# A change to a kernel

A Trainium2 kernel in raw Bass. Each change is traced through the code before it is run; then its result is given, and at the end why.

## The inputs

From the reference program:

~~~python
D_MODEL = 2048
BATCH = 1
SEQ = 256
DEPTH = 1
N_HEADS = 8
HEAD_DIM = 128
ATTN_DIM = N_HEADS * HEAD_DIM
IDX_HEADS = 16
IDX_DIM = 64
TOPK_MAX = 256
Q_BLOCK = 128
NUM_BUCKETS = 32
MAX_DISTANCE = 128
CONV_CH = 1024
CONV_WIDTH = 31
D_FF = 5632
FFN_RES_WEIGHT = 0.5
EPS = 1e-6
IN_SPLITS = (ATTN_DIM,
             ATTN_DIM,
             ATTN_DIM,
             IDX_HEADS * IDX_DIM,
             IDX_DIM,
             IDX_HEADS,
             2 * CONV_CH,
             2 * D_MODEL)
IN_DIM = int(sum(IN_SPLITS))
IN_OFFSETS = tuple(int(o) for o in np.cumsum(IN_SPLITS)[:-1])
kernel_name = "hybrid_dsa_conformer_gated_macaron"
_drawn_inputs = setup_inputs
def setup_inputs(seed: int = 0) -> dict:
    key = jax.random.key(seed)
    ks = iter(jax.random.split(key, 32))
    f32 = jnp.float32
    def w(shape, fan_in):
        return jax.random.normal(next(ks), (DEPTH,) + shape, f32) * fan_in ** -0.5
    def gain(n):
        return 1.0 + 0.05 * jax.random.normal(next(ks), (DEPTH, n), f32)
    def small(n, s=0.02):
        return s * jax.random.normal(next(ks), (DEPTH, n), f32)
    x = jax.random.normal(next(ks), (BATCH, SEQ, D_MODEL), f32)
    rel_bias = 0.5 * jax.random.normal(next(ks), (NUM_BUCKETS, N_HEADS), f32)
    return {
        "x": x,
        "rel_bias": rel_bias,
        "ffn1_pre_g": gain(D_MODEL),
        "ffn1_wg": w((D_MODEL, D_FF), D_MODEL),
        "ffn1_wu": w((D_MODEL, D_FF), D_MODEL),
        "ffn1_wd": w((D_FF, D_MODEL), D_FF),
        "ffn1_post_g": gain(D_MODEL),
        "mix_pre_g": gain(D_MODEL),
        "w_in": w((D_MODEL, IN_DIM), D_MODEL),
        "b_gate": small(2 * D_MODEL, 0.1),
        "w_o": w((ATTN_DIM, D_MODEL), ATTN_DIM),
        "conv_dw": w((CONV_WIDTH, CONV_CH), CONV_WIDTH),
        "conv_dw_b": small(CONV_CH),
        "conv_ln_g": gain(CONV_CH),
        "conv_ln_b": small(CONV_CH),
        "w_pw2": w((CONV_CH, D_MODEL), CONV_CH),
        "w_out": w((D_MODEL, D_MODEL), D_MODEL),
        "mix_post_g": gain(D_MODEL),
        "ffn2_pre_g": gain(D_MODEL),
        "ffn2_wg": w((D_MODEL, D_FF), D_MODEL),
        "ffn2_wu": w((D_MODEL, D_FF), D_MODEL),
        "ffn2_wd": w((D_FF, D_MODEL), D_FF),
        "ffn2_post_g": gain(D_MODEL),
    }
def setup_inputs(seed=0):
    import zlib
    import numpy as np
    out = dict(_drawn_inputs(seed))
    spreads = {}
    factors = {'conv_ln_b': 4.273, 'ffn2_post_g': 3.581}
    for name, (base, spread) in spreads.items():
        noise = np.random.default_rng([zlib.crc32(name.encode()), seed]).standard_normal(out[name].shape)
        drawn = base * np.exp(spread * noise) if base else spread * noise
        out[name] = __import__('jax').numpy.asarray(drawn.astype(out[name].dtype))
    for name, factor in factors.items():
        out[name] = (out[name] * factor).astype(out[name].dtype)
    return out
~~~

## The kernel

This version passes the check below. Parts that the changes do not touch are left out, as marked.

~~~python
import numpy as np
import concourse.bass as bass
from concourse import mybir
from contextlib import ExitStack
P = 128
D = 2048
SEQ = 256
TT = SEQ // P
KT = D // P
FF = 5632
FT = FF // P
CW = 512
EPS = 1e-6
HEADS, HD = 8, 128
IH, IDIM = 16, 64
CONV = 1024
CT = CONV // P
TAPS = 31
PAD = TAPS - 1
TOPK = 64
BUCKETS = 32
RING = 4
SK = 2
BLK = D // CW
KB = CW // P
NH = 2 * BLK
HW = CW // 2
# ... lines 28 to 38 left out
UP_CHUNKS = FF // CW
UP_SLABS = 2 * KT // SK
DOWN_SLABS = FT // SK
FFN_LEFT = [2, 2]
FFN_SLABS = UP_CHUNKS * UP_SLABS + BLK * DOWN_SLABS
def mix_chunks():
    plan = [("a0", 8, 0), ("gt0", 8, 1), ("kiwi", 4, None), ("a1", 8, 0), ("gt1", 8, 1)]
    plan += [(f"qk{i}", 8, i % 2) for i in range(6)]
    plan += [(f"v{i}", 8, i) for i in range(2)]
    plan += [(f"gc{i}", 8, i % 2) for i in range(BLK)]
# ... lines 49 to 55 stand in the diff
        at += slabs
        if buf is not None:
            freed[buf] += 1
    return table, at, freed
MIX, MIX_END, MIX_FREED = mix_chunks()
SEVEN = (1, 3, 5, 6)
SUMMED = UP_CHUNKS - 1
DOWN_SEVEN = (9, 11, 13, 15, 17, 19)
PLAIN = [q for q in range(DOWN_SLABS) if q not in DOWN_SEVEN]
FRONT = PLAIN[:1] + [q for two in zip(PLAIN[1:], DOWN_SEVEN) for q in two]
REST = [q for q in PLAIN if q not in FRONT]
HALF_SLABS = 2 * DOWN_SLABS
REST2, REST3 = HALF_SLABS + 2 * len(FRONT), HALF_SLABS + 2 * len(FRONT) + len(REST)
CONVERT = {0: (0,), 1: (1,), 2: (2,), 3: (3, 4), 4: (5,), 5: (6,), 6: (7,), 7: (8,), 8: (9,), 10: (10,)}
# ... lines 70 to 75 stand in the diff
M1, M5, M6, M7 = range(4)
C11, C21, C12, C22 = range(4)
S5, S6, S3, S7 = range(4)
P_SUM, R_SUM, Z_SUM = range(3)
def build(nc, x, rel_bias, f1_wg, f1_wu, f1_wd, f1_post, w_in, b_gate, w_o, conv_dw,
          w_pw2, w_out, mix_post, f2_wg, f2_wu, f2_wd, f2_post,
# ... lines 82 to 85 left out
    with ctx:
        at = [nc.sbuf_base + (-nc.sbuf_base) % 64]
        WORD = 2048
        def sb(name, shape, dt=f32, over=None):
            size = 4 * int(np.prod(shape[1:]))
            size += -size % 32
            off = at[0] if over is None else over
            if over is None:
                at[0] += size
            return nc.alloc_sbuf_tensor_at(name, shape, dt, offset=off), off
        ident, _ = sb("ident", [P, P])
        mean_w, _ = sb("mean_w", [P, P])
        vec, _ = sb("vec", [P, 80])
        fsq, _ = sb("fsq", [P, TT, BLK])
        stat, _ = sb("stat", [P, 56])
        minus_half, _ = sb("minus_half", [P, 1])
        at[0] += -at[0] % WORD
        wsum, _ = sb("wsum", [P, 3, CW])
        wsum_hi, _ = sb("wsum_hi", [P, 3, CW], f32r)
        res, _ = sb("res", [P, TT, D])
        act_hi, o_act = sb("act_hi", [P, NH, TT, 2, P], f32r)
        act_lo, _ = sb("act_lo", [P, NH, TT, 2, P], f32r)
        fout, _ = sb("fout", [P, NH, TT, HW], over=o_act)
        raw, _ = sb("raw", [P, RING, SK * CW])
        whi, _ = sb("whi", [P, RING, SK * CW], f32r)
        wlo, _ = sb("wlo", [P, RING, SK * CW], f32r)
# ... lines 112 to 114 left out
        h_f, _ = sb("h_f", [P, FT, SEQ], over=o_hlo)
        gpost, o_gpost = sb("gpost", [P, D])
# ... lines 117 to 119 left out
        junk, _ = sb("junk", [P, D], over=o_nat)
        bgate, o_bgate = sb("bgate", [P, 2, CW])
        assert o_bgate == o_sg + 4 * TT * CW
        comb, _ = sb("comb", [P, 4, CW], over=o_sg)
        down_wsum_lo, _ = sb("down_wsum_lo", [P, 3, CW], f32r, over=o_nat - 4 * CW)
        o_dsum = o_act + 4 * TT * 2 * CW
        down_hi, _ = sb("down_hi", [P, len(DOWN_SEVEN), 4, P], f32r, over=o_dsum)
        o_dlo = o_dsum + 16 * P * len(DOWN_SEVEN)
        down_lo, _ = sb("down_lo", [P, len(DOWN_SEVEN), 4, P], f32r, over=o_dlo)
        down_sum, _ = sb("down_sum", [P, len(DOWN_SEVEN), 4, P], over=o_dlo)
        assert o_dlo + 16 * P * len(DOWN_SEVEN) <= o_act + 8 * KT * SEQ
        small, _ = sb("small", [P, TT, NSMALL])
        dwt, _ = sb("dwt", [P, CT, TAPS])
        assert at[0] <= nc.sbuf_usable_end, at[0]
        x_t, _ = sb("x_t", [P, NH, TT, 2, P], over=h_end - 4 * KT * SEQ)
        at[0] = o_h
        asum_hi, _ = sb("asum_hi", [P, len(SEVEN), 4, P], f32r)
        asum_lo, o_asum_lo = sb("asum_lo", [P, len(SEVEN), 4, P], f32r)
        asum, _ = sb("asum", [P, len(SEVEN), 4, P], over=o_asum_lo)
        afull, _ = sb("afull", [P, TT, 2, P])
        wsum_lo, _ = sb("wsum_lo", [P, 3, CW], f32r)
        raw_deep, _ = sb("raw_deep", [P, DEEP - RING, SK * CW])
        assert at[0] <= o_hlo, at[0]
        at[0] = o_h
        conv_in, o_cin = sb("conv_in", [P, CT, PAD + SEQ])
        at[0] += -at[0] % 512
        conv_out, o_cout = sb("conv_out", [P, CT, SEQ])
        qi_t, o_qi = sb("qi_t", [P, IH // 2, SEQ])
        ki_t, _ = sb("ki_t", [P, 2, SEQ])
        q_t, o_q = sb("q_t", [P, HEADS, SEQ])
        k_t, _ = sb("k_t", [P, HEADS, SEQ])
        v_n, _ = sb("v_n", [P, TT, HEADS * HD])
        bias, _ = sb("bias", [P, HEADS, SPAN])
        gconv, o_gconv = sb("gconv", [P, BLK, TT, CW])
        score, o_score = sb("score", [P, SPAN])
        work, o_work = sb("work", [P, SPAN])
        addmask, _ = sb("addmask", [P, SPAN])
        p_t, o_pt = sb("p_t", [P, 2, SPAN])
        rel_rows, _ = sb("rel_rows", [HEADS, RELS])
        assert at[0] <= h_end, at[0]
        squares, _ = sb("squares", [P, CT, SEQ], over=o_cin)
        conv_hi, _ = sb("conv_hi", [P, CT, SEQ], f32r, over=o_cin)
        conv_lo, _ = sb("conv_lo", [P, CT, SEQ], f32r, over=o_cout)
        attn_hi, _ = sb("attn_hi", [P, HEADS, SEQ], f32r, over=o_qi)
# ... lines 164 to 169 stand in the diff
        chan, _ = sb("chan", [P, 2, SEQ], over=o_pt + 4 * SEQ)
        ki_pad, _ = sb("ki_pad", [P, TT, 2, P], over=o_pt)
        small_t, _ = sb("small_t", [NSMALL, SEQ], over=o_pt + 4 * TT * 2 * P)
        dw_rows, _ = sb("dw_rows", [TAPS, CONV], over=o_gconv)
        onehot, _ = sb("onehot", [BUCKETS, RELS + 1], over=o_gconv + 4096)
        relb, _ = sb("relb", [BUCKETS, HEADS], over=o_gconv + 4096 + 4 * (RELS + 1))
        banks = ctx.enter_context(nc.psum_tensor("banks", [P, 8, CW], f32))
        acc = banks[:].rearrange("p (b t) n -> p b t n", t=TT)
        msc = banks[:, 4:8, :]
        blocks = msc.rearrange("p b (c t) -> p (b c) t", t=SEQ)
# ... lines 180 to 184 left out
        def k_tile(operand, kt, t):
            if operand is act_hi or operand is act_lo:
                return operand[:, kt // 2, t, kt % 2, :]
            return operand[:, kt, t * P:(t + 1) * P]
        def sem(name):
            return ctx.enter_context(nc.semaphore(name))
        raw_full = [sem(f"raw_full{i}") for i in range(DEEP)]
        hi_ready, lo_ready, mm_done = sem("hi_ready"), sem("lo_ready"), sem("mm_done")
        acc_free = [sem("acc_free0"), sem("acc_free1"), sem("acc_free2")]
        x_full = [sem(f"x_full{b}") for b in range(BLK)]
        xt_full = [sem(f"xt_full{h}") for h in range(NH)]
        first_tile = sem("first_tile")
        consts_ready, vec_loaded = sem("consts_ready"), sem("vec_loaded")
        res_ready, act_psum, acthi_ready, actlo_ready = sem("res_ready"), sem("act_psum"), sem("acthi_ready"), sem("actlo_ready")
        squared, tile0_done = sem("squared"), sem("tile0_done")
        ssq_ready, root_asked, root_ready = sem("ssq_ready"), sem("root_asked"), sem("root_ready")
        h_psum, hf_ready, hhi_ready, hlo_ready = sem("h_psum"), sem("hf_ready"), sem("hhi_ready"), sem("hlo_ready")
        asum_ready, asumhi_ready, asumlo_ready = sem("asum_ready"), sem("asumhi_ready"), sem("asumlo_ready")
        wsum_ready, wsumhi_ready, wsumlo_ready, wsum_used = (
# ... lines 204 to 209 stand in the diff
        dve_step = sem("dve_step")
        zeros_ready, mixrows_full = sem("zeros_ready"), sem("mixrows_full")
        tr_psum, tr_evicted = sem("tr_psum"), sem("tr_evicted")
        kiwi_evicted = sem("kiwi_evicted")
        glu_ready = sem("glu_ready")
        bias_out, bias_full = sem("bias_out"), sem("bias_full")
        conv_tap = sem("conv_tap")
        ln_psum, ln_centred, ln_squares, ln_scaled, convf_ready, convhi_ready, convlo_ready = (
            sem("ln_psum"), sem("ln_centred"), sem("ln_squares"), sem("ln_scaled"), sem("convf_ready"),
            sem("convhi_ready"), sem("convlo_ready"))
        ln_var, ln_std = sem("ln_var"), sem("ln_std")
        chan_summed = sem("chan_summed")
        dots_ready, relu_ready, score_added, score_masked, sel_ready, mask_ready = (
            sem("dots_ready"), sem("relu_ready"), sem("score_added"), sem("score_masked"),
            sem("sel_ready"), sem("mask_ready"))
        logit_psum, max_ready, exp_ready, prob_ready, pt_psum, pt_ready, pv_psum, athi_ready, atlo_ready = (
            sem("logit_psum"), sem("max_ready"), sem("exp_ready"), sem("prob_ready"), sem("pt_psum"),
            sem("pt_ready"), sem("pv_psum"), sem("athi_ready"), sem("atlo_ready"))
        bgate_full, gate_ready = [sem("bgate_full0"), sem("bgate_full1")], sem("gate_ready")
        mixed_ready, mixed_psum, mixhi_ready, mixlo_ready = sem("mixed_ready"), sem("mixed_psum"), sem("mixhi_ready"), sem("mixlo_ready")
# ... lines 230 to 236 left out
        PRE = [0, KT, 2 * KT]
        DWB, LNG, LNB = 3 * KT, 3 * KT + CT, 3 * KT + 2 * CT
        NVEC = 3 * KT + 3 * CT
        RSTD, RPOST, TMP, MX, NMX, RSUM, RINV, MAX8 = 0, 2, 4, 8, 12, 16, 20, 32
        ffn_base = [0, MIX_END]
        freed0 = [[0, 0], MIX_FREED]
        LAST = [(FFN_SLABS, 1, BLK - 1), (MIX_END, MIX["out3"][2], BLK - 1), (MIX_END + FFN_SLABS, 1, BLK - 1)]
# ... lines 244 to 254 stand in the diff
                one(2 * k, 0)
                one(2 * k + 1, 1)
            one(SUMMED, 0)
        def raw_slot(j, deep):
            s = j % DEEP if deep else j % RING
            return (raw[:, s, :] if s < RING else raw_deep[:, s - RING, :]), raw_full[s]
        def loads_in_up(f, c, j):
            before = UP_LOADS * f if j % DEEP >= RING else (MIX_END // RING - UP_LOADS) * f
            return before + UP_SLABS // DEEP * c + j // DEEP + 1
        def loads_behind_up(f, n):
            return n // RING + 1 - UP_LOADS * (f + 1)
        w_up = [(f1_wg, f1_wu), (f2_wg, f2_wu)]
        w_down = [f1_wd, f2_wd]
        def rows(w):
            return w.rearrange("(k p) n -> p k n", p=P)
        def slot_view(t, slot, kts, width):
            return t[:, slot, 0:kts * width].rearrange("p (k n) -> p k n", n=width)
        block = ctx.enter_context(nc.Block())
        @block.sync
        def _(sp):
            def load(j, src, slabs_done, kts=SK, width=CW, deep=False):
                if slabs_done is not None:
                    sp.wait_ge(lo_ready, slabs_done)
                dst, full = raw_slot(j, deep)
                sp.dma_start(dst[:, 0:kts * width].rearrange("p (k n) -> p k n", n=width), src).then_inc(full, 16)
# ... lines 280 to 287 left out
            def ffn(f):
# ... lines 289 to 311 left out
                plan = [(o, q) for q in range(DOWN_SLABS) for o in (0, 1)]
# ... lines 313 to 316 left out
            def chunk(name, w, col, width=CW, kts=SK):
                n0, slabs, _, _ = MIX[name]
                for j in range(slabs):
                    load(j, rows(w)[:, j * kts:(j + 1) * kts, col:col + width], n0 + j - RING + 1, kts, width)
# ... lines 321 to 324 left out
            chunk("a1", w_in, GLU_AT + CW)
            chunk("gt1", w_in, GLU_AT + CONV + CW)
            for i, col in enumerate((QI_AT, QI_AT + CW, Q_AT, Q_AT + CW, K_AT, K_AT + CW)):
                chunk(f"qk{i}", w_in, col)
            for i in range(2):
                chunk(f"v{i}", w_in, V_AT + i * CW)
            for i in range(BLK):
                chunk(f"gc{i}", w_in, GATE_AT + D + i * CW)
            for i in range(BLK):
                chunk(f"pw{i}", w_pw2, i * CW)
# ... lines 335 to 342 stand in the diff
            for t, a, b in stores:
                sp.wait_ge(res_ready, 2 * (NH + TILED) + (b if t == 0 else NH + 1 + LAST_ADDS.index((a, b))))
                sp.dma_start(ov[:, t, a * HW:b * HW], res[:, t, a * HW:b * HW]).then_inc(stored, 16)
            sp.wait_ge(stored, 16 * len(stores))
        @block.gpsimd
        def _(pool):
# ... lines 349 to 353 left out
            def load_gpost(g):
                pool.dma_start(gpost[:], g.rearrange("(o n) -> o n", o=1).to_broadcast([P, D])).then_inc(gpost_full, 16)
# ... lines 356 to 418 left out
        def _(act):
# ... lines 420 to 422 left out
            def hi(j, done, loads, first=False, kts=SK, width=CW, deep=False):
                src, full = raw_slot(j, deep)
                act.wait_ge(full, 16 * loads)
                if not first:
                    act.wait_ge(mm_done, done)
                elif j == 0:
                    nc.scalar.activation(whi[:, 0, 0:CW], raw[:, 0, 0:CW], ACT.Copy).then_inc(first_tile, 1)
                    nc.scalar.activation(whi[:, 0, CW:SK * CW], raw[:, 0, CW:SK * CW], ACT.Copy).then_inc(hi_ready, 1)
                    return
                nc.scalar.activation(whi[:, j % RING, 0:kts * width], src[:, 0:kts * width],
                                     ACT.Copy).then_inc(hi_ready, 1)
# ... lines 434 to 446 left out
            def row_squares(p, t):
# ... lines 448 to 454 left out
                nc.scalar.activation(junk[:], res[:, t, :], ACT.Square,
                                     accum_out=stat[:, TMP + t:TMP + t + 1]).then_inc(ssq_ready, 1)
# ... lines 457 to 502 left out
            def down_squares(done, buf, o):
                for t in range(TT):
                    chunk_squares(done, buf, o, t)
            def ffn(f):
# ... lines 507 to 543 left out
                def summed(c, group):
                    first = isinstance(c, int) and c == 1
                    def hi_at(j):
                        hi(j, base + UP_SLABS * c + j - RING + 1, loads_in_up(f, c, j), deep=True)
                    for q in range(UP_SLABS // 2):
                        seven = seven_before(f, c, SEVEN.index(q)) if q in SEVEN else None
# ... lines 550 to 571 left out
                def quad(half, n, q):
                    if q in DOWN_SEVEN:
                        seven = down_seven(f, half, DOWN_SEVEN.index(q))
# ... lines 575 to 586 left out
                def squares_of(o, first):
                    act.wait_ge(gained, 3 * f + o + 1)
                    for t in range(TT):
                        nc.scalar.activation(comb[:, first + t, :], comb[:, first + t, :], ACT.Square,
                                             accum_out=fsq[:, t, o:o + 1]).then_inc(squared, 1)
# ... lines 592 to 627 left out
            def span(name, a, b):
                for j in range(a, b):
                    hi_in(name, j)
            def produced(name):
                n0, slabs, buf, _ = MIX[name]
# ... lines 633 to 652 left out
            def half(i):
# ... lines 654 to 775 left out
            def exponentials(k):
                if k < HEADS:
                    lg, s = logit[k % 2], k % 2 * 2
                    act.wait_ge(max_ready, k + 1)
                    nc.scalar.activation(lg[:, 0:SEQ], lg[:, 0:SEQ], ACT.Exp, bias=stat[:, NMX + s:NMX + s + 1],
                                         accum_out=stat[:, RSUM + s:RSUM + s + 1])
                    nc.scalar.activation(lg[:, SEQ:SPAN], lg[:, SEQ:SPAN], ACT.Exp, bias=stat[:, NMX + s + 1:NMX + s + 2],
                                         accum_out=stat[:, RSUM + s + 1:RSUM + s + 2]).then_inc(exp_ready, 1)
# ... lines 784 to 791 left out
            for i in range(BLK):
                span(f"wo{i}", 0, 4)
                nxt = f"ga{i + 1}" if i < BLK - 1 else "out0"
                span(nxt, 0, 2)
                sigmoid_gate(f"ga{i}", sg[:])
                span(nxt, 2, 8)
                act.wait_ge(mixed_psum, i + 1)
# ... lines 799 to 808 stand in the diff
        def _(dve):
            steps = [0]
            def link(ins):
                steps[0] += 1
                ins.then_inc(dve_step, 1)
                dve.wait_ge(dve_step, steps[0])
            def lo(j, ready, kts=SK, width=CW, deep=False):
                dve.wait_ge(hi_ready, ready)
                n = kts * width
                nc.vector.tensor_tensor(wlo[:, j % RING, 0:n], raw_slot(j, deep)[0][:, 0:n], whi[:, j % RING, 0:n],
                                        ALU.subtract).then_inc(lo_ready, 1)
            roots = [0]
            def ask_root(dst, src, scale, eps):
                roots[0] += 1
                nc.vector.tensor_scalar(dst, src, scale, eps, ALU.mult, ALU.add).then_inc(root_asked, 1)
# ... lines 824 to 863 left out
            def act_lo_half(p, h, a=0, b=TT):
                dve.wait_ge(acthi_ready, half_count(p, h, b - 1))
                for k in range(2):
                    kt = 2 * h + k
                    src = x_t[:, h, a:b, k, :] if p == 0 else block_tiles(kt % NH, a, b)
                    ins = nc.vector.scalar_tensor_tensor(out=act_lo[:, h, a:b, k, :], in0=src,
# ... lines 870 to 876 left out
            def start_phase(p, lo_at):
                add = add_half if p else lambda h: None
# ... lines 879 to 937 left out
            def times_gain(sub, buf, o):
                for t in range(TT):
                    ins = gain_tile(sub, buf, o, t)
                ins.then_inc(acc_free[buf], 1)
            def ffn(f):
                base, p = ffn_base[f], 2 * f
                def act_sums(i):
# ... lines 945 to 948 left out
                    a11, a12, a21, a22 = (afull[:, t, k, :] for t in range(TT) for k in range(2))
# ... lines 950 to 956 left out
                def hidden_of_first():
                    dve.wait_ge(mm_done, base + UP_SLABS)
                    dve.wait_ge(acc_free[0], freed0[f][0] + 1)
                    for t in range(TT):
                        ins = nc.vector.scalar_tensor_tensor(out=nat[:, t, :], in0=acc[:, 1, t, :], scalar=stat[:, RSTD + t:RSTD + t + 1],
                                                             in1=sg[:, t, :], op0=ALU.mult, op1=ALU.mult)
                    ins.then_inc(acc_free[1], 1)
                def hidden(c):
                    dve.wait_ge(silu_ready, SUMMED * f + c)
                    dve.wait_ge(h_psum, UP_CHUNKS * f + c)
                    for t in range(TT):
                        ins = nc.vector.scalar_tensor_tensor(out=nat[:, t, :], in0=comb[:, C12 + t, :], scalar=stat[:, RSTD + t:RSTD + t + 1],
                                                             in1=comb[:, C11 + t, :], op0=ALU.mult, op1=ALU.mult)
                    ins.then_inc(hidden_ready, 1)
                def weight_sums(seven, loads, j, opens, deep=False):
                    if not opens:
                        dve.wait_ge(wsumlo_ready, seven)
                    halves = []
                    for n in j, j + 1:
                        slab, full = raw_slot(n, deep)
                        dve.wait_ge(full, 16 * loads)
                        halves += slab[:, 0:CW], slab[:, CW:2 * CW]
                    b11, b21, b12, b22 = halves
                    nc.vector.tensor_tensor(wsum[:, P_SUM, :], b11, b12, ALU.add).then_inc(wsum_ready, 1)
                    dve.wait_ge(wsum_ready, 4 * seven + 1)
                    nc.vector.tensor_tensor(wsum[:, R_SUM, :], wsum[:, P_SUM, :], b22, ALU.add).then_inc(wsum_ready, 1)
                    nc.vector.tensor_tensor(b12, b12, b22, ALU.add).then_inc(wsum_ready, 1)
                    dve.wait_ge(wsum_ready, 4 * seven + 2)
                    nc.vector.tensor_tensor(wsum[:, Z_SUM, :], wsum[:, R_SUM, :], b21, ALU.add).then_inc(wsum_ready, 1)
                def weight_sums_lo(seven, low=wsum_lo):
                    dve.wait_ge(wsumhi_ready, seven + 1)
# ... lines 988 to 994 stand in the diff
                    dve.wait_ge(combined, combined_count(f, c, 2))
                    nc.vector.tensor_tensor(comb[:, C12:C22 + 1, :], comb[:, C22:C22 + 1, :].to_broadcast([P, 2, CW]),
                                            comb[:, C12:C11:-1, :], ALU.subtract).then_inc(combined, 2)
                def combine_last(c, group, done):
                    dve.wait_ge(mm_done, done)
                    dve.wait_ge(combined, combined_count(f, c, 4))
                    nc.vector.tensor_tensor(comb[:], comb[:], banks[:, 4 * group:4 * group + 4, :], ALU.add).then_inc(combined, 1)
                def summed(c, group):
                    first = isinstance(c, int) and c == 1
                    n0 = base + UP_SLABS * c
                    for q in range(UP_SLABS // 2):
                        seven = seven_before(f, c, SEVEN.index(q)) if q in SEVEN else None
# ... lines 1007 to 1032 left out
                def hidden_sums(c):
                    i, q = DOWN_SEVEN.index(2 * c + 1), 2 * c + 1
                    a11, a12, a21, a22 = (h_f[:, 2 * q + k, t * P:(t + 1) * P] for t in range(TT) for k in range(2))
# ... lines 1036 to 1059 left out
                def quad(half, n, q, between=None):
                    if q in DOWN_SEVEN:
                        seven = down_seven(f, half, DOWN_SEVEN.index(q))
# ... lines 1063 to 1106 left out
            def lo_in(name, j, kts=SK, width=CW):
                lo(j, MIX[name][0] + j + 1, kts, width)
            taps = [0]
            def conv(n):
                for s in range(taps[0], min(taps[0] + n, CT * TAPS)):
# ... lines 1112 to 1117 left out
                    else:
                        dve.wait_ge(conv_tap, s - 1)
                        ins = nc.vector.scalar_tensor_tensor(out=dst, in0=src, scalar=dwt[:, c, w:w + 1], in1=dst,
# ... lines 1121 to 1123 left out
            def produced(name):
                n0, slabs, buf, _ = MIX[name]
# ... lines 1126 to 1139 left out
            def gate_bias(name, g, dst):
                buf = produced(name)
                dve.wait_ge(bgate_full[g % 2], 16 * (g // 2 + 1))
                for t in range(TT):
                    ins = nc.vector.scalar_tensor_tensor(out=dst[:, t, :], in0=acc[:, buf, t, :], scalar=stat[:, RSTD + t:RSTD + t + 1],
                                                         in1=bgate[:, g % 2, :], op0=ALU.mult, op1=ALU.add)
                ins.then_inc(acc_free[buf], 1)
            def add_scores(u):
                t, n, at0 = (1, SEQ, 0) if u % 2 == 0 else (0, P, SEQ)
                dve.wait_ge(relu_ready, u + 1)
                for a, dst in ((0, score), (1, work)):
# ... lines 1151 to 1154 left out
                    else:
                        dve.wait_ge(score_added, 2 * (u - 2) + a + 1)
                        ins = nc.vector.scalar_tensor_tensor(out=d, in0=src, scalar=w, in1=d, op0=ALU.mult, op1=ALU.add)
# ... lines 1158 to 1169 left out
            def attend(k):
# ... lines 1171 to 1182 left out
                if k < HEADS:
# ... lines 1184 to 1189 left out
                    for i, a, n in ((0, 0, SEQ), (1, SEQ, P)):
                        ins = nc.vector.tensor_tensor_reduce(out=lg[:, a:a + n], in0=lg[:, a:a + n], in1=addmask[:, a:a + n],
                                                             scale=1.0, scalar=2 * TAKEN, op0=ALU.add, op1=ALU.max,
                                                             accum_out=stat[:, MX + s + i:MX + s + i + 1])
# ... lines 1194 to 1273 left out
            nc.vector.tensor_scalar(addmask[:], addmask[:], MASKED, None, ALU.mult).then_inc(sel_ready, 1)
            dve.wait_ge(bias_full, 32 * HEADS)
            def gate_conv(i):
                buf = produced(f"pw{i}")
                dve.wait_ge(gate_ready, i + 1)
                nc.vector.tensor_tensor(gconv[:, i], gconv[:, i], acc[:, buf], ALU.mult).then_inc(acc_free[buf], 1)
            for g in range(24):
                lo_in(f"pw{g // 4}" if g < 16 else "ga0", g % 4 if g < 16 else g - 16)
                if g == 3:
                    gate_bias("gc3", 3, gconv[:, 3])
                    dve.wait_ge(mask_ready, 1)
                if g % 4 == 3 and 7 <= g < 20:
# ... lines 1286 to 1291 stand in the diff
                gate_bias(f"ga{i}", BLK + i, sg)
                nxt = f"ga{i + 1}" if i < BLK - 1 else "out0"
                for j in range(8):
                    lo_in(nxt, j)
                    if j == 3:
                        buf = produced(f"wo{i}")
                        dve.wait_ge(gate_ready, BLK + i + 1)
                        nc.vector.tensor_tensor(sg[:], sg[:], acc[:, buf], ALU.mult).then_inc(acc_free[buf], 1)
                        dve.wait_ge(acc_free[buf], MIX[f"wo{i}"][3] + 1)
                        if i:
# ... lines 1302 to 1316 stand in the diff
                    last_add(2, 1)
                    last_gain(2)
                finish(2, t)
                dve.wait_ge(root_ready, roots[0])
                for a, b in LAST_ADDS if t else [(h, h + 2) for h in range(0, NH, 2)]:
                    add_tile(a, t, b).then_inc(res_ready, 1 if t else 2)
        @block.tensor
        def _(pe):
            def mm(o, a, b, **kw):
                return nc.tensor.matmul(o, a, b, **kw)
            def slab_tile(t, j, ready, buf, hi_, lo_, first, last, kts=SK, width=CW):
                pe.wait_ge(lo_ready, ready)
# ... lines 1329 to 1336 left out
            def slab(j, ready, buf, hi_, lo_, first, last, kts=SK, width=CW, opening=False):
                vh, vl = slot_view(whi, j % RING, kts, width), slot_view(wlo, j % RING, kts, width)
                for k in range(kts):
                    kt = first + k
                    o = [acc[:, buf, t, 0:width] for t in range(TT)]
                    if opening and k == 0:
                        pe.wait_ge(first_tile, 1)
                    elif k == opening:
                        pe.wait_ge(hi_ready, ready)
                    for t in range(TT):
                        mm(o[t], k_tile(hi_, kt, t), vh[:, k, :], start=kt == 0, stop=False)
                    for t in range(TT):
                        mm(o[t], k_tile(lo_, kt, t), vh[:, k, :], start=False, stop=False)
                    if k == 0:
                        pe.wait_ge(lo_ready, ready)
                    for t in range(TT):
                        ins = mm(o[t], k_tile(hi_, kt, t), vl[:, k, :], start=False, stop=kt == last)
                ins.then_inc(mm_done, 1)
# ... lines 1355 to 1375 left out
            def start_phase(p, args_of):
# ... lines 1377 to 1380 left out
                else:
# ... lines 1382 to 1389 left out
                    for j in range(TILED):
                        pe.wait_ge(actlo_ready, half_count(p, j, 1))
                        slab_tile(1, *args_of(j)).then_inc(mm_done, 1)
                        if j < 2:
                            act_half(p, 3 + j)
                for j in range(TILED, NH):
                    pe.wait_ge(actlo_ready, half_count(p, j))
# ... lines 1397 to 1402 stand in the diff
                    def args_of(j):
                        return j, base + j + 1, j // 8, act_hi, act_lo, (j % 8) * SK, KT - 1
                    for m in range(2):
                        if f:
                            pe.wait_ge(acc_free[m], freed0[f][m])
                        if m == 0:
                            start_phase(p, args_of)
# ... lines 1410 to 1449 stand in the diff
                    for q in range(UP_SLABS // 2):
                        if q in SEVEN:
                            i = SEVEN.index(q)
                            if i == 0 and first:
                                for m in range(2):
                                    pe.wait_ge(acc_free[m], freed0[f][m] + 1)
                                pe.wait_ge(asumlo_ready, ASUMS * f + len(SEVEN))
                            elif i == 0:
                                pe.wait_ge(combined, combined_count(f, c - 1, 5))
                            acts = [[t[:, q, m, k, :] for t in (act_hi, act_lo)] for m, k in ((0, 0), (0, 1), (1, 1))]
# ... lines 1460 to 1480 left out
                def quad(half, n, q):
                    if q in DOWN_SEVEN:
                        i = DOWN_SEVEN.index(q)
                        acts = [[k_tile(t, 2 * q + k, m) for t in (h_hi, h_lo)] for m, k in ((0, 0), (0, 1), (1, 1))]
# ... lines 1485 to 1509 left out
                def args_of(j):
                    n = REST3 + len(REST) - RING + j
                    return n, down0 + n + 1, 1, h_hi, h_lo, REST[j - RING] * SK, FT - 1
                last_slabs(p + 1, args_of)
            def slabs(name, a, b, hi_=act_hi, lo_=act_lo, kts=SK, width=CW):
                n0, count, buf, freed = MIX[name]
                if a == 0:
                    pe.wait_ge(acc_free[buf], freed)
                def args_of(j):
                    return j, n0 + j + 1, buf, hi_, lo_, j * kts, count * kts - 1, kts, width
                ahead = RING if name == f"out{BLK - 1}" else 0
# ... lines 1521 to 1526 stand in the diff
                    pe.wait_ge(tr_evicted, i - 1)
                emit(KB * (i % 2)).then_inc(tr_psum, 1)
            def tr_nat(i):
                tr(i, lambda b0: transposed(nat[:], b0, KB))
            def tr_dw(b0):
# ... lines 1532 to 1591 left out
            n0 = MIX["kiwi"][0]
# ... lines 1593 to 1650 left out
            for i in range(BLK):
                slabs(f"wo{i}", 0, 4, attn_hi, attn_lo)
                for j in range(8):
                    if i < BLK - 1:
                        slabs(f"ga{i + 1}", j, j + 1)
                    else:
                        if j == 6:
                            pe.wait_ge(mixlo_ready, BLK)
                        slabs("out0", j, j + 1, mix_hi, mix_lo)
                    if j == 3:
                        pe.wait_ge(mixed_ready, i + 1)
# ... lines 1662 to 1669 stand in the diff
        "ffn2_wg", "ffn2_wu", "ffn2_wd", "ffn2_post_g"]
_COLUMNS = ["ffn1_pre_g", "mix_pre_g", "ffn2_pre_g", "conv_dw_b", "conv_ln_g", "conv_ln_b"]
def x_tiles(x):
    return np.ascontiguousarray(x.reshape(TT, P, NH, 2, P).transpose(4, 2, 0, 3, 1))
def columns(inputs):
    return np.ascontiguousarray(np.concatenate([np.asarray(inputs[n]).reshape(-1, P).T for n in _COLUMNS], axis=1))
# ... lines 1676 to 1702 left out
~~~

## The check

Each version is built for the chip and then run in the instruction-level simulator with its race detector on. The run must end, and the outputs must be finite and agree with the reference within bounds. A version can fail by a data race, a semaphore race, a deadlock, NaN or inf, wrong values, a read of memory that it has not written, or a refusal by the build. The simulator fills memory that was never written with NaN and refuses most reads of bytes that still belong to an earlier tile. The race detector takes semaphore waits and drains, with what follows from them, as order. Queue order serves between TensorE's matmuls and transposes, except in the row-tile case below; on another engine it does not order a compute instruction's write after an earlier compute instruction's read, whatever the distance. It also counts as data races, when nothing orders them, two engines on one PSUM bank and 32-partition quadrant, reads included; two matmuls from different row tiles of one tiling mode into one bank and quadrant; and two Pool instructions in which different Q7 cores both read or both write the same 16 partitions, the cores being counted from each operand's start partition. A wait on an engine's compute instruction covers its earlier compute instructions. Most reads of SBUF or PSUM bytes last written under another tensor's name are refused, padding included.

## Change 1, to the kernel above

~~~diff
--- before.py
+++ after.py
@@ -49,7 +49,7 @@
     plan += [(f"pw{i}", 4, i % 2) for i in range(BLK)]
     for i in range(BLK):
         plan += [(f"ga{i}", 8, 0), (f"wo{i}", 4, 1)]
-    plan += [(f"out{i}", 8, i % 2) for i in range(BLK)]
+    plan += [("out0", 8, 0), ("out1", 8, None), ("out2", 8, None), ("out3", 8, 1)]
     at, freed, table = FFN_SLABS, list(FFN_LEFT), {}
     for name, slabs, buf in plan:
         table[name] = (at, slabs, buf, None if buf is None else freed[buf])
@@ -70,6 +70,9 @@
 SEVENS = len(SEVEN) * SUMMED + 2 * len(DOWN_SEVEN)
 ASUMS = len(SEVEN) + len(DOWN_SEVEN)
 COMBINES = SUMMED + 2
+OUT_SEVEN = (1, 3, 5, 6)
+OUT_SUMMED = SEVENS
+OUT_COMBINED = 5 * COMBINES - 1
 SCRATCH = 2048
 DEEP = 2 * RING
 UP_LOADS = UP_CHUNKS * UP_SLABS // DEEP
@@ -164,6 +167,11 @@
         attn_lo, _ = sb("attn_lo", [P, HEADS, SEQ], f32r, over=o_gpost)
         mix_hi, _ = sb("mix_hi", [P, KT, SEQ], f32r, over=o_q)
         mix_lo, _ = sb("mix_lo", [P, KT, SEQ], f32r, over=o_q + KT * SEQ * 4)
+        out_hi, _ = sb("out_hi", [P, len(OUT_SEVEN), 4, P], f32r, over=o_cin)
+        out_lo, o_olo = sb("out_lo", [P, len(OUT_SEVEN), 4, P], f32r, over=o_cin + 16 * P * len(OUT_SEVEN))
+        out_sum, _ = sb("out_sum", [P, len(OUT_SEVEN), 4, P], over=o_olo)
+        out_wsum_lo, _ = sb("out_wsum_lo", [P, 3, CW], f32r, over=o_gconv)
+        assert o_olo + 16 * P * len(OUT_SEVEN) <= o_qi
         relu_d, _ = sb("relu_d", [P, 2, 2 * SEQ], over=o_sg)
         logit = [sb("logit0", [P, SPAN], over=o_score)[0], sb("logit1", [P, SPAN], over=o_work)[0]]
         ln_rstd, _ = sb("ln_rstd", [P, 1, SEQ], over=o_pt)
@@ -204,6 +212,8 @@
             sem("wsum_ready"), sem("wsumhi_ready"), sem("wsumlo_ready"), sem("wsum_used"))
         outer_copied, combined, silu_ready, hidden_ready = (
             sem("outer_copied"), sem("combined"), sem("silu_ready"), sem("hidden_ready"))
+        outsum_ready, outhi_ready, outlo_ready, out_gained = (
+            sem("outsum_ready"), sem("outhi_ready"), sem("outlo_ready"), sem("out_gained"))
         last_added, gained = sem("last_added"), sem("gained")
         gpost_full = sem("gpost_full")
         stored = sem("stored")
@@ -244,11 +254,11 @@
         LAST_ADDS = [(0, 2), (2, 4), (4, 6), (6, 7), (7, 8)]
         LEFT = [FFN_LEFT, MIX_FREED, [n + m for n, m in zip(MIX_FREED, FFN_LEFT)]]
         def seven_before(f, c, i=0):
-            return SEVENS * f + len(SEVEN) * (c - 1) + i
+            return (SEVENS + len(OUT_SEVEN)) * f + len(SEVEN) * (c - 1) + i
         def down_seven(f, half, i=0):
-            return SEVENS * f + len(SEVEN) * SUMMED + len(DOWN_SEVEN) * half + i
+            return (SEVENS + len(OUT_SEVEN)) * f + len(SEVEN) * SUMMED + len(DOWN_SEVEN) * half + i
         def combined_count(f, c, n):
-            return (5 * COMBINES - 1) * f + 5 * (c - 1) + n
+            return (OUT_COMBINED + 5) * f + 5 * (c - 1) + n
         def summed_chunks(loop, one):
             one(1, 1)
             with loop(1, SUMMED // 2) as k:
@@ -335,8 +345,10 @@
             for i in range(BLK):
                 chunk(f"ga{i}", w_in, GATE_AT + i * CW)
                 chunk(f"wo{i}", w_o, i * CW)
-            for i in range(BLK):
-                chunk(f"out{i}", w_out, i * CW)
+            chunk("out0", w_out, 0)
+            for j in range(2 * KT // SK):
+                load(j, rows(w_out)[:, j // 2 * SK:j // 2 * SK + SK, bass.ts(1 + j % 2, CW)], MIX["out1"][0] + j - RING + 1)
+            chunk("out3", w_out, (BLK - 1) * CW)
             ffn(1)
             ov = out.rearrange("(t p) n -> p t n", p=P)
             stores = [(0, 0, 4), (0, 4, 8)] + [(1, *halves) for halves in LAST_ADDS]
@@ -799,10 +811,39 @@
                 if i == 0:
                     act.wait_ge(pv_psum, HEADS)
                 nc.scalar.activation(mix_hi[:, KB * i:KB * i + KB, :], half(i), ACT.Copy).then_inc(mixhi_ready, 1)
-            for i in range(1, BLK):
-                span(f"out{i}", 0, 4)
-                down_squares(MIX[f"out{i}"][0], MIX[f"out{i - 1}"][2], i - 1)
-                span(f"out{i}", 4, 8)
+                for k, q in enumerate(OUT_SEVEN):
+                    if q // 2 == i:
+                        act.wait_ge(outsum_ready, k + 1)
+                        nc.scalar.activation(out_hi[:, k], out_sum[:, k], ACT.Copy).then_inc(outhi_ready, 1)
+            def hi_out(j):
+                n = MIX["out1"][0] + j
+                hi(j, n - RING + 1, loads_behind_up(0, n))
+            def out_squares(o, first):
+                act.wait_ge(out_gained, o)
+                for t in range(TT):
+                    nc.scalar.activation(comb[:, first + t, :], comb[:, first + t, :], ACT.Square,
+                                         accum_out=fsq[:, t, o:o + 1]).then_inc(squared, 1)
+            for q in range(KT // SK):
+                seven = OUT_SUMMED + OUT_SEVEN.index(q) if q in OUT_SEVEN else None
+                hi_out(2 * q)
+                if q in OUT_SEVEN:
+                    act.wait_ge(wsum_ready, 4 * seven + 3)
+                hi_out(2 * q + 1)
+                if q in OUT_SEVEN:
+                    act.wait_ge(wsum_ready, 4 * seven + 4)
+                    act.wait_ge(wsum_used, seven)
+                    nc.scalar.activation(wsum_hi[:], wsum[:], ACT.Copy).then_inc(wsumhi_ready, 1)
+                if q == 0:
+                    down_squares(MIX["out1"][0], MIX["out0"][2], 0)
+                if q == OUT_SEVEN[-1] + 1:
+                    act.wait_ge(wsum_used, OUT_SUMMED + len(OUT_SEVEN))
+                    nc.scalar.activation(comb[:, C11, :], banks[:, M1, :], ACT.Copy)
+                    nc.scalar.activation(comb[:, C22, :], banks[:, M5, :], ACT.Copy).then_inc(outer_copied, 1)
+            span("out3", 0, 4)
+            out_squares(1, C11)
+            span("out3", 4, 6)
+            out_squares(2, C12)
+            span("out3", 6, 8)
             ffn(1)
             down_squares(*LAST[2])
         @block.vector
@@ -988,7 +1029,7 @@
                     nc.vector.tensor_tensor(low[:], wsum[:], wsum_hi[:], ALU.subtract).then_inc(wsumlo_ready, 1)
                 def combine(c, group):
                     b = 4 * (1 - group)
-                    dve.wait_ge(outer_copied, COMBINES * f + c)
+                    dve.wait_ge(outer_copied, (COMBINES + 1) * f + c)
                     nc.vector.tensor_tensor(comb[:, C12, :], comb[:, C11, :], banks[:, b + M6, :], ALU.add).then_inc(combined, 1)
                     dve.wait_ge(combined, combined_count(f, c, 1))
                     nc.vector.tensor_tensor(comb[:, C21, :], comb[:, C12, :], banks[:, b + M7, :], ALU.add).then_inc(combined, 1)
@@ -1286,6 +1327,13 @@
                     gate_conv(g // 4 - 1)
                 if g % 2 == 1 and g >= 3:
                     attend((g - 3) // 2)
+            def out_sums(k, block):
+                a11, a12, a21, a22 = (blocks[:, block + n, t * P:(t + 1) * P] for t in range(TT) for n in range(2))
+                link(nc.vector.tensor_copy(out_sum[:, k, S3, :], a21))
+                link(nc.vector.tensor_tensor(out_sum[:, k, S5, :], out_sum[:, k, S3, :], a22, ALU.subtract))
+                nc.vector.tensor_tensor(out_sum[:, k, S7, :], a11, out_sum[:, k, S3, :], ALU.subtract)
+                link(nc.vector.tensor_tensor(out_sum[:, k, S6, :], out_sum[:, k, S5, :], a11, ALU.subtract))
+                nc.vector.tensor_tensor(out_sum[:, k, S3, :], out_sum[:, k, S6, :], a12, ALU.add).then_inc(outsum_ready, 1)
             for i in range(BLK):
                 for j in range(4):
                     lo_in(f"wo{i}", j)
@@ -1302,15 +1350,68 @@
                             dve.wait_ge(mixed_psum, i)
                         nc.vector.tensor_tensor(nat[:], sg[:], gconv[:, i], ALU.add).then_inc(mixed_ready, 1)
                     if j == 7:
+                        dve.wait_ge(mixed_psum, i + 1)
+                        for k, q in enumerate(OUT_SEVEN):
+                            if q // 2 == i:
+                                out_sums(k, KB * (i % 2) + 2 * (q % 2))
                         dve.wait_ge(mixhi_ready, i + 1)
                         nc.vector.tensor_tensor(mix_lo[:, KB * i:KB * i + KB, :], blocks[:, KB * (i % 2):KB * (i % 2) + KB, :],
                                                 mix_hi[:, KB * i:KB * i + KB, :], ALU.subtract).then_inc(mixlo_ready, 1)
+                        for k, q in enumerate(OUT_SEVEN):
+                            if q // 2 == i:
+                                dve.wait_ge(outhi_ready, k + 1)
+                                nc.vector.tensor_tensor(out_lo[:, k], out_sum[:, k], out_hi[:, k],
+                                                        ALU.subtract).then_inc(outlo_ready, 1)
             dve.wait_ge(gpost_full, 32)
-            for i in range(1, BLK):
-                for j in range(8):
-                    lo_in(f"out{i}", j)
-                    if j == 3:
-                        times_gain(1, MIX[f"out{i - 1}"][2], i - 1)
+            def out_weight_sums(seven, loads, j):
+                dve.wait_ge(wsumlo_ready, seven)
+                dve.wait_ge(raw_full[j % RING], 16 * loads)
+                dve.wait_ge(raw_full[(j + 1) % RING], 16 * loads)
+                b11, b21, b12, b22 = (raw[:, (j + u) % RING, k * CW:(k + 1) * CW] for u in range(2) for k in range(2))
+                nc.vector.tensor_tensor(wsum[:, P_SUM, :], b11, b12, ALU.add).then_inc(wsum_ready, 1)
+                dve.wait_ge(wsum_ready, 4 * seven + 1)
+                nc.vector.tensor_tensor(wsum[:, R_SUM, :], wsum[:, P_SUM, :], b22, ALU.add).then_inc(wsum_ready, 1)
+                nc.vector.tensor_tensor(b12, b12, b22, ALU.add).then_inc(wsum_ready, 1)
+                dve.wait_ge(wsum_ready, 4 * seven + 2)
+                nc.vector.tensor_tensor(wsum[:, Z_SUM, :], wsum[:, R_SUM, :], b21, ALU.add).then_inc(wsum_ready, 1)
+            def out_combine():
+                dve.wait_ge(outer_copied, COMBINES + 1)
+                nc.vector.tensor_tensor(comb[:, C12, :], comb[:, C11, :], banks[:, M6, :], ALU.add).then_inc(combined, 1)
+                dve.wait_ge(combined, OUT_COMBINED + 1)
+                nc.vector.tensor_tensor(comb[:, C21, :], comb[:, C12, :], banks[:, M7, :], ALU.add).then_inc(combined, 1)
+                dve.wait_ge(combined, OUT_COMBINED + 2)
+                nc.vector.tensor_tensor(comb[:, C12:C22 + 1, :], comb[:, C22:C22 + 1, :].to_broadcast([P, 2, CW]),
+                                        comb[:, C12:C11:-1, :], ALU.subtract).then_inc(combined, 2)
+            def out_gain(o, first):
+                dve.wait_ge(combined, OUT_COMBINED + 5)
+                nc.vector.tensor_tensor(fout[:, 2 * o:2 * o + 2].rearrange("p h t n -> p t h n"),
+                                        comb[:, first:first + TT, :].rearrange("p t (h n) -> p t h n", n=HW),
+                                        gpost[:, o * CW:(o + 1) * CW].rearrange("p (u h n) -> p u h n", u=1, n=HW)
+                                        .to_broadcast([P, TT, 2, HW]), ALU.mult).then_inc(out_gained, 1)
+            n0 = MIX["out1"][0]
+            for q in range(KT // SK):
+                seven = OUT_SUMMED + OUT_SEVEN.index(q) if q in OUT_SEVEN else None
+                if q in OUT_SEVEN:
+                    out_weight_sums(seven, loads_behind_up(0, n0 + 2 * q), 2 * q)
+                for j in 2 * q, 2 * q + 1:
+                    lo(j, n0 + j + 1)
+                if q in OUT_SEVEN:
+                    dve.wait_ge(wsumhi_ready, seven + 1)
+                    nc.vector.tensor_tensor(out_wsum_lo[:], wsum[:], wsum_hi[:], ALU.subtract).then_inc(wsumlo_ready, 1)
+                if q == 0:
+                    times_gain(1, MIX["out0"][2], 0)
+                if q == OUT_SEVEN[-1] + 1:
+                    out_combine()
+            for j in range(8):
+                lo_in("out3", j)
+                if j == 0:
+                    dve.wait_ge(mm_done, MIX["out3"][0])
+                    dve.wait_ge(combined, OUT_COMBINED + 4)
+                    nc.vector.tensor_tensor(comb[:], comb[:], banks[:, 4:8, :], ALU.add).then_inc(combined, 1)
+                if j == 1:
+                    out_gain(1, C11)
+                if j == 2:
+                    out_gain(2, C12)
             ffn(1)
             for t in range(TT):
                 if t:
@@ -1397,6 +1498,40 @@
                     slab(*args_of(j))
                     if p and j < 6:
                         act_half(p, j + 2)
+            def seven_products(seven, ready, g, group, opens, closes, acts, sums, low):
+                u, b = g + 1, 1 - group
+                a11, a12, a22 = acts
+                a3, a5, a6, a7 = ([t[:, n, :] for t in sums] for n in (S3, S5, S6, S7))
+                b11, b21, b12q, b22 = ([t[:, s, k * CW:(k + 1) * CW] for t in (whi, wlo)]
+                                       for s, k in ((g, 0), (g, 1), (u, 0), (u, 1)))
+                bp, br, bz = ([t[:, n, :] for t in (wsum_hi, low)] for n in (P_SUM, R_SUM, Z_SUM))
+                m1, m5, m6, m7 = (banks[:, 4 * b + n, :] for n in (M1, M5, M6, M7))
+                m2, m4, m3 = (banks[:, 4 * group + n, :] for n in (C11, C21, C12))
+                def high(o, x, w, opens=False):
+                    mm(o, x[0], w[0], start=opens, stop=False)
+                    mm(o, x[1], w[0], start=False, stop=False)
+                def low_pass(o, x, w, closes=False):
+                    return mm(o, x[0], w[1], start=False, stop=closes)
+                pe.wait_ge(hi_ready, ready)
+                high(m1, a11, b11, opens)
+                high(m2, a12, b21)
+                pe.wait_ge(lo_ready, ready)
+                low_pass(m1, a11, b11, closes)
+                low_pass(m2, a12, b21).then_inc(mm_done, 1)
+                pe.wait_ge(hi_ready, ready + 1)
+                high(m3, a3, b22)
+                high(m7, a7, b12q, opens)
+                pe.wait_ge(lo_ready, ready + 1)
+                low_pass(m3, a3, b22)
+                low_pass(m7, a7, b12q, closes).then_inc(mm_done, 1)
+                pe.wait_ge(wsumhi_ready, seven + 1)
+                high(m5, a5, bp, opens)
+                high(m6, a6, br, opens)
+                high(m4, a22, bz)
+                pe.wait_ge(wsumlo_ready, seven + 1)
+                low_pass(m5, a5, bp, closes)
+                low_pass(m6, a6, br, closes)
+                low_pass(m4, a22, bz).then_inc(wsum_used, 1)
             def ffn(f):
                 base, p = ffn_base[f], 2 * f
                 def up0():
@@ -1410,40 +1545,6 @@
                             continue
                         for j in range(8, 16):
                             slab(*args_of(j))
-                def seven_products(seven, ready, g, group, opens, closes, acts, sums, low):
-                    u, b = g + 1, 1 - group
-                    a11, a12, a22 = acts
-                    a3, a5, a6, a7 = ([t[:, n, :] for t in sums] for n in (S3, S5, S6, S7))
-                    b11, b21, b12q, b22 = ([t[:, s, k * CW:(k + 1) * CW] for t in (whi, wlo)]
-                                           for s, k in ((g, 0), (g, 1), (u, 0), (u, 1)))
-                    bp, br, bz = ([t[:, n, :] for t in (wsum_hi, low)] for n in (P_SUM, R_SUM, Z_SUM))
-                    m1, m5, m6, m7 = (banks[:, 4 * b + n, :] for n in (M1, M5, M6, M7))
-                    m2, m4, m3 = (banks[:, 4 * group + n, :] for n in (C11, C21, C12))
-                    def high(o, x, w, opens=False):
-                        mm(o, x[0], w[0], start=opens, stop=False)
-                        mm(o, x[1], w[0], start=False, stop=False)
-                    def low_pass(o, x, w, closes=False):
-                        return mm(o, x[0], w[1], start=False, stop=closes)
-                    pe.wait_ge(hi_ready, ready)
-                    high(m1, a11, b11, opens)
-                    high(m2, a12, b21)
-                    pe.wait_ge(lo_ready, ready)
-                    low_pass(m1, a11, b11, closes)
-                    low_pass(m2, a12, b21).then_inc(mm_done, 1)
-                    pe.wait_ge(hi_ready, ready + 1)
-                    high(m3, a3, b22)
-                    high(m7, a7, b12q, opens)
-                    pe.wait_ge(lo_ready, ready + 1)
-                    low_pass(m3, a3, b22)
-                    low_pass(m7, a7, b12q, closes).then_inc(mm_done, 1)
-                    pe.wait_ge(wsumhi_ready, seven + 1)
-                    high(m5, a5, bp, opens)
-                    high(m6, a6, br, opens)
-                    high(m4, a22, bz)
-                    pe.wait_ge(wsumlo_ready, seven + 1)
-                    low_pass(m5, a5, bp, closes)
-                    low_pass(m6, a6, br, closes)
-                    low_pass(m4, a22, bz).then_inc(wsum_used, 1)
                 def summed(c, group):
                     first = isinstance(c, int) and c == 1
                     n0 = base + UP_SLABS * c
@@ -1521,6 +1622,7 @@
                 for j in range(a, b - ahead):
                     slab(*args_of(j))
                 if ahead:
+                    pe.wait_ge(combined, OUT_COMBINED + 5)
                     last_slabs(2, lambda j: args_of(count - RING + j))
             def tr(i, emit):
                 if i >= 2:
@@ -1662,8 +1764,22 @@
                         if i >= 2:
                             pe.wait_ge(mixlo_ready, i - 1)
                         transposed(nat[:], KB * (i % 2), KB).then_inc(mixed_psum, 1)
-            for i in range(1, BLK):
-                slabs(f"out{i}", 0, 8, mix_hi, mix_lo)
+            n0 = MIX["out1"][0]
+            for q in range(KT // SK):
+                if q in OUT_SEVEN:
+                    i = OUT_SEVEN.index(q)
+                    if i == 0:
+                        pe.wait_ge(acc_free[0], MIX["out0"][3] + 1)
+                        pe.wait_ge(acc_free[1], MIX["out3"][3])
+                    pe.wait_ge(outlo_ready, i + 1)
+                    acts = [[k_tile(t, 2 * q + k, m) for t in (mix_hi, mix_lo)] for m, k in ((0, 0), (0, 1), (1, 1))]
+                    seven_products(OUT_SUMMED + i, n0 + 2 * q + 1, 2 * q % RING, 1, i == 0, i == len(OUT_SEVEN) - 1,
+                                   acts, [out_hi[:, i], out_lo[:, i]], out_wsum_lo)
+                else:
+                    for j in 2 * q, 2 * q + 1:
+                        slab(j, n0 + j + 1, 2 + j % 2, mix_hi, mix_lo, SK * q, KT - 1)
+            pe.wait_ge(combined, OUT_COMBINED + 4)
+            slabs("out3", 0, 8, mix_hi, mix_lo)
             ffn(1)
 _INS = ["x", "rel_bias", "ffn1_wg", "ffn1_wu", "ffn1_wd", "ffn1_post_g", "w_in",
         "b_gate", "w_o", "conv_dw", "w_pw2", "w_out", "mix_post_g",
~~~

### Trace

1. The diff, hunk by hunk.
 - Plan: `out1`, `out2` get buffer None; `out0` buf 0, `out3` buf 1.
 - Constants: `OUT_SEVEN=(1,3,5,6)`, `OUT_SUMMED=SEVENS`, `OUT_COMBINED=5*COMBINES-1`.
 - SBUF: `out_hi` at `o_cin`, `out_lo`/`out_sum` behind it, `out_wsum_lo` on `gconv`.
 - Semaphores: `outsum_ready`, `outhi_ready`, `outlo_ready`, `out_gained`; the counts for f=1 are shifted.
 - SP: out1 and out2 slabs are loaded alternately.
 - ACT: after each `mix_hi` copy, `out_hi` copies; then an out loop with `wsum_hi`, `comb` copies and squares.
 - DVE: `outer_copied` count, `out_sums`, `out_lo`, weight sums, combine, gains.
 - PE: `seven_products` moves outward; a wait on `combined` comes before the last slabs; a new out loop on banks 0-7.

2. Bank map. `acc` has two banks per buffer. In `seven_products` with group=1, b=0, so M1, M5, M6, M7 are banks 0, 1, 2, 3, and m2, m4, m3 are banks 4, 5, 6. The plain slabs use `2 + j % 2`: even j goes to banks 4,5 (C11, C21) and odd j to banks 6,7 (C12, C22). The loads give even j column block 1 and odd j block 2, which fits. q=0 is plain and starts all four banks; q=7 is plain and stops them. The flags are consistent: M1 to M7 open at i=0 and close at i=3.

3. Could q=0 overwrite banks 4-7 while the mixed transposes are still read? PE passes `pe.wait_ge(mixlo_ready, BLK)` at j=6 of out0, and DVE increments `mixlo_ready` only after `mixhi_ready` and after its `out_sums`. Both readers are finished by then.

4. Space of the new tensors. `conv_in` is 8*286*4 = 9152 bytes, and `conv_out` adds 8192 after alignment, so `o_qi` lies at least 17344 above `o_cin`. `out_hi` takes 8192 and `out_lo` 8192, 16384 in all, so the assert holds. `conv_hi` and `conv_lo` were read by the pw matmuls. DVE has consumed the later wo0 chunk before its first `out_sums`, so those readers are over.

5. `out_sums` inside DVE. The copy of a21 into S3 is linked, S5 is linked, S7 is not, S6 is linked, then S3 is rewritten. Does the rewrite of S3 race with the read by S7? `link` on S6 waits for S6, and a wait on an instruction covers the earlier ones, so S7 is covered. Each instruction has at most one PSUM input, which the Trainium skill's PSUM page demands of VectorE.

6. Who else touches the banks that `out_sums` reads? For i=0, k=0, q=1: `out_sums(0, KB*0 + 2*1)` reads blocks 2 and 3. Each block is 256 fp32, so both lie in bank 5. The DVE wait in front is `dve.wait_ge(mixed_psum, i + 1)`, value 1.
 ACT at the same i has `act.wait_ge(mixed_psum, i + 1)`, then for i=0 `act.wait_ge(pv_psum, HEADS)`, then `nc.scalar.activation(mix_hi[:, 0:4, :], half(0), ACT.Copy)`. The body of `half` is left out. DVE's `mix_lo` subtracts `mix_hi[KB*i:...]` from `blocks[KB*(i%2):...+KB]`, however, so the copy's source must be blocks 0-3, banks 4 and 5, on all 128 partitions.

7. Does a line order the two reads of bank 5?
 - ACT before DVE: `dve.wait_ge(mixhi_ready, i + 1)` stands after `out_sums`, not before it.
 - DVE before ACT: `act.wait_ge(outsum_ready, k + 1)` stands after the `mix_hi` activation.
 - Through `pv_psum`: its target HEADS is attention work on PE, and no printed link ties it to `out_sums` of this pass.
 - Earlier DVE waits: `mixhi_ready` of pass i-1 covers only the earlier copy.
 - The DVE and ACT instructions before these are lo/hi slabs; `lo_in(nxt, 7)` waits for `hi_ready` of slab 7, which ACT issues before its `mix_hi` copy. That orders nothing about the copy.
 So both engines are released by the same `mixed_psum` increment and read the same bank and quadrants. The old code had the `mixhi_ready` wait before DVE's only read of the blocks.

8. Other passes. i=1, q=3: blocks 4+2=6 and 7, bank 7; ACT reads banks 6 and 7. i=2, q=5: blocks 2 and 3, bank 5. i=3, q=6: blocks 4 and 5, bank 6. Every pass has the same unordered pair. The Trainium skill's PSUM page says ScalarE reading with VectorE reading in one bank and 32-partition quadrant raises `PSUM_COLLISION`, reads against reads included, and the check counts it as a data race.

9. Could a deadlock come first? ACT waits `outsum_ready` after its copy; DVE has already done the sums without needing ACT. DVE then waits `mixhi_ready`, already signalled, and `outhi_ready` k+1, which ACT gives after `outsum_ready`. No cycle. The counts k+1 run 1, 2, 3, 4, with two sums at i=2? Only q=5 has 5//2=2, while 6//2=3, so one sum per pass.

10. Out loop semaphores. At seven=SEVENS, `wsumlo_ready >= SEVENS` is met from ffn(0). DVE increments `wsum_ready` three times before ACT's wait at +3 (P, R, b12), then Z at +4. ACT converts slab 2q+1 after the b12 rewrite, and DVE's `lo` waits for it. `combined` moves 1, 1, 2 and then 1 for the final add: +5, matching `combined_count(1,...)`. `seven_before` shifts by 4 and `outer_copied` by one, matching one combine.

11. Tail. PE waits for `combined` +4 before out3 writes banks 2,3, after M6 and M7 were read. DVE's add of banks 4-7 waits `mm_done` at `MIX["out3"][0]`, the end of q=7. PE's wait for +5 stands before the last four slabs; DVE reaches it at j=0, needing only hi of slab 0. That closes without a cycle. ACT's copies of banks 0,1 and DVE's reads of banks 2,3 are on different banks and are ordered by `outer_copied`.

12. Weighing. Slots, counts, space and flags hold in the printed lines. The certain fault is the ACT `mix_hi` copy beside DVE's `out_sums` in one PSUM bank, first at i=0 in bank 5, with no wait in either direction. The values would be right in a simple simulation, so the forecast is a report from the race detector rather than wrong values.

Verdict before the run: it fails with a data race (chance of passing: 4 in 100).

### Result

The version failed with a data race.

~~~text
PsumBankConflict: PSUM bank conflict (core 0): DVE READ(banks) and the earlier Activation READ(banks) both use PSUM bank 5, partitions 0-31, and nothing orders them: the earlier instruction is Activation instruction #718 and engine DVE is only synchronized with Activation instructions through #717.
Prior Instruction I-3335 : ACT Activation wait:S[pv_psum]>=8 out=[dt.float32r@mix_hi_105_set:[[4096, 128], [1, 1024]]] in=[dt.float32@banks_set+2048:[[4096, 128], [1, 1024]], 0, 1, 0] func=ActivationFunctionType.Copy  update:S[mixhi_ready]++1
Current Instruction I-6831 : DVE TensorCopy wait:S[mixed_psum]>=1 out=[dt.float32@out_sum_109_set+256:[[2048, 128], [1, 128]]] in=[dt.float32@banks_set+2688:[[4096, 128], [1, 128]]]  update:S[dve_step]++1
~~~

## Trying a fix

Step 7 found this fault: Activation instruction #718 is the `mix_hi` copy at i=0, and the DVE TensorCopy is the first one in `out_sums`, both in bank 5. `dve.wait_ge(mixhi_ready, i + 1)` must precede `out_sums`; the ACT copy already waits for `mixed_psum`.

~~~diff
--- before.py
+++ after.py
@@ -1351,9 +1351,8 @@
                         nc.vector.tensor_tensor(nat[:], sg[:], gconv[:, i], ALU.add).then_inc(mixed_ready, 1)
                     if j == 7:
-                        dve.wait_ge(mixed_psum, i + 1)
+                        dve.wait_ge(mixhi_ready, i + 1)
                         for k, q in enumerate(OUT_SEVEN):
                             if q // 2 == i:
                                 out_sums(k, KB * (i % 2) + 2 * (q % 2))
-                        dve.wait_ge(mixhi_ready, i + 1)
                         nc.vector.tensor_tensor(mix_lo[:, KB * i:KB * i + KB, :], blocks[:, KB * (i % 2):KB * (i % 2) + KB, :],
                                                 mix_hi[:, KB * i:KB * i + KB, :], ALU.subtract).then_inc(mixlo_ready, 1)
~~~

With the wait in front, every DVE read of the blocks follows the ACT copy in all four passes, and PE's transposes follow through ACT's own wait on `mixed_psum`. ACT signals `mixhi_ready` before it waits for `outsum_ready`, so no cycle arises, and no count or address changes. The remaining risk is a second fault in the new out loop or in a left-out wait of ffn(1), which this stop hid. Chance of passing: 76 in 100.

The patched version passed the check.

The pass confirms the cause and this order: in each pass the copy now comes before the sums, and nothing stopped the check afterwards. It cures the fault, since both engines' reads of the bank are now ordered. The patched version was not run on a chip. The try's words that PE's transposes "follow" have the direction wrong: the transposes come before the copy, through ACT's wait on `mixed_psum`, and so before DVE's reads. No other printed place needs mending.

## Why change 1 failed

The rule comes from the check and the Trainium skill's PSUM page: ScalarE and VectorE reads of one bank and quadrant at once raise `PSUM_COLLISION` and mostly return wrong data. Before the change, DVE's only read of these blocks, the `mix_lo` subtraction, stood behind its wait for the copy. A chip is at risk whenever both engines read that bank and quadrant at once; the failing version was not run on one.

The trace in hindsight. Step 7 decided it, with step 6's bank arithmetic. Step 6 inferred the operand of `half`, whose body is left out, and the message's `banks_set+2048` over 1024 elements confirms it. Some side remarks are false. Step 9: "`mixhi_ready`, already signalled": nothing orders the copy before that DVE wait, as step 7 itself shows; nor is DVE sure to have "already done the sums" when ACT waits for them. The deadlock verdict holds because neither the copy nor the sums need the other. Step 11: "needing only hi of slab 0": the final add also waits for `mm_done` at `MIX["out3"][0]` and `combined` at +4. Step 4's "those readers are over" leans on `produced`, whose body is left out in part. The patched version, which differs from the failing one only in these waits, passed the simulator, settling for the check the space, flag, count and deadlock doubts of steps 2, 4 and 9 to 11.

To carry over. When a change adds a second engine's reads of a PSUM bank after one producer semaphore, check that waits, direct or through other engines, put one read after the other's completion: two reads of one bank and quadrant collide too, and a wait placed after the new reads does not put them behind the other reader.
